# A change to a kernel

A Trainium2 kernel in Tile. Each change is traced through the code before it is run; then its result is given, and at the end why.

## The inputs

From the reference program:

~~~python
D_MODEL = 1024
BATCH = 1
SEQ = 512
DEPTH = 1
CHUNK = 64
GMLP_BLOCK = 128
GMLP_WIDTH = D_MODEL
GMLP_GROUPS = 8
GMLP_GROUP_DIM = GMLP_WIDTH // GMLP_GROUPS
MLSTM_HEADS = 4
MLSTM_HEAD_DIM = 256
MLSTM_WIDTH = MLSTM_HEADS * MLSTM_HEAD_DIM
CONV_K = 4
FFN_DIM = 4 * D_MODEL
EPS = 1e-6
OFF_U = 0
OFF_V = OFF_U + GMLP_WIDTH
OFF_Q = OFF_V + GMLP_WIDTH
OFF_K = OFF_Q + MLSTM_WIDTH
OFF_MV = OFF_K + MLSTM_WIDTH
OFF_O = OFF_MV + MLSTM_WIDTH
OFF_I = OFF_O + MLSTM_WIDTH
OFF_F = OFF_I + MLSTM_HEADS
OFF_GA = OFF_F + MLSTM_HEADS
OFF_GB = OFF_GA + D_MODEL
IN_COLS = OFF_GB + D_MODEL
_first_inputs = first_inputs
_narrow_inputs = first_inputs
DEPTH_2 = 2
HEAD_DIM = 64
A_HEADS = 4
DILATED_PATTERNS = ((128, 1), (512, 4), (2048, 16))
WIN_BLOCK = 64
B_HEADS = 8
MLA_Q_LORA = 384
MLA_KV_LORA = 256
MLA_NOPE = 64
MLA_ROPE = 32
MLA_V = 64
ROPE_THETA = 10000.0
C_HEADS = 4
DIFF_QK = 32
DIFF_V = 64
D_FF = 2816
QUERY_BLOCK = 128
NEG_INF = -1e30
def setup_inputs(seed=0):
    out = dict(first_inputs(seed))
    for name, value in second_inputs(seed + 1).items():
        if name != "x":
            out[name + "_2"] = value
    return out
def setup_inputs(seed=0):
    import zlib
    import numpy as np
    out = dict(_drawn_inputs(seed))
    spreads = {}
    factors = {'conv_b': 6.487,
     'ffn1_norm_2': 8.0,
     'mix_norm_2': 8.0,
     'mla_q_norm_2': 8.0,
     'mla_w_uq_2': 5.788,
     'mla_kv_norm_2': 8.0,
     'diff_lambda_q1_2': 8.0,
     'diff_lambda_k1_2': 8.0,
     'diff_lambda_q2_2': 8.0,
     'diff_lambda_k2_2': 8.0,
     'diff_head_norm_2': 41.789,
     'ffn2_norm_2': 8.0,
     'final_norm_2': 8.061}
    for name, (base, spread) in spreads.items():
        noise = np.random.default_rng([zlib.crc32(name.encode()), seed]).standard_normal(out[name].shape)
        drawn = base * np.exp(spread * noise) if base else spread * noise
        out[name] = __import__('jax').numpy.asarray(drawn.astype(out[name].dtype))
    for name, factor in factors.items():
        out[name] = (out[name] * factor).astype(out[name].dtype)
    return out
~~~

## The kernel

This version passes the check below. Parts that the changes do not touch are left out, as marked.

~~~python
import math
from contextlib import ExitStack
import numpy as np
import concourse.bass as bass
import concourse.tile as tile
from concourse import mybir
from concourse._compat import with_exitstack
F32 = mybir.dt.float32
F32R = mybir.dt.float32r
I32 = mybir.dt.int32
AF = mybir.ActivationFunctionType
ALU = mybir.AluOpType
AX = mybir.AxisListType
PSUM = bass.MemoryType.PSUM
P = 128
T = 512
NT = 4
D = 1024
KT = 8
EPS = 1e-6
NEG = -1e30
PRIO = 0
SLOT = 1032
CYCLE = 1 / 2400.0
FF1 = 4096
FF2 = 2816
NF2 = FF2 // P
PAR = {}
_n = 0
# ... lines 30 to 36 stand in the diff
    _n += _w
NPAR = _n
CST = {}
_n = 0
for _name, _w in [("ident", 128), ("selp", 512), ("mrot", 128), ("g", 896), ("bones", 2), ("inv", 1), ("ph", 1),
                  ("p2h", 1), ("p2l", 1)]:
    CST[_name] = (_n, _n + _w)
# ... lines 44 to 50 left out
for _g in range(8):
    FM1 += [("u", _g), ("ga", _g)]
FM1_AT = {k: i for i, k in enumerate(FM1)}
FM2 = ["aq0", "aq1", "ak0", "ak1", "cq0", "cq1", "cq2", "ckv0", "ckv1", "kpe", "dq0", "dq1", "dk0", "dk1"]
FM2_AT = {k: i for i, k in enumerate(FM2)}
TWO_PI = 2.0 * math.pi
CW1 = 6.28125
CW2 = float(np.float32(np.frombuffer(np.uint32(
    np.frombuffer(np.float32(TWO_PI - CW1).tobytes(), np.uint32)[0] & 0xFFFFF000).tobytes(), np.float32)[0]))
CW3 = float(np.float32(TWO_PI - CW1 - CW2))
MAGIC = 12582912.0
MIX_ORDER = [6, 7, 0, 1, 2, 3, 4, 5]
# ... lines 63 to 68 stand in the diff
class Chain:
    def __init__(self, net, gen):
        self.net, self.gen, self.at, self.done = net, gen, net.t, False
        net.chains.append(self)
        self.run()
    def run(self):
        while not self.done and self.at <= self.net.t:
            self.step()
    def step(self):
        try:
            self.at = self.net.t + next(self.gen)
        except StopIteration:
            self.done = True
            self.net.chains.remove(self)
    def finish(self):
        while not self.done:
            self.step()
def drain(gen):
    while True:
# ... lines 88 to 91 left out
class Net:
    def __init__(self, ctx, tc, a, dbg=None):
# ... lines 94 to 96 left out
        self.cp = pool("const", 1)
# ... lines 98 to 101 left out
        self.ps = pool("psum", 1, space=PSUM)
# ... lines 103 to 106 left out
        par = self.cp.tile([P, NPAR], F32, name="par")
        self.cst, self.parp = cst, par
        self.x = self.cp.tile([P, KT, T], F32, name="x")
        nc.sync.dma_start(out=par, in_=a["par"])
        self.ones = self.cp.tile([P, 2], F32, name="ones")
        nc.gpsimd.memset(self.ones, 1.0)
        self.mhalf = self.cp.tile([P, 8], F32, name="mhalf")
        nc.gpsimd.memset(self.mhalf, -0.5)
    def par(self, name, i=0, n=1):
        s = PAR[name][0] + i
        return self.parp[:, s:s + n]
    def c(self, name):
        s, e = CST[name]
        return self.cst[:, s:e]
    def slot(self, name, dt=F32R):
        return self.big.tile([P, SLOT], dt, name=name, tag="slot")
    def tmp(self, name, dt=F32, n=T):
        t = self.tp.tile([P, T], dt, name=name, tag="tmp")
        return t if n == T else t[:, :n]
    def tiny(self, name, n=8, tag=None, bufs=None):
        return self.sp.tile([P, n], F32, name=name, tag=tag or f"tiny{n}", **({"bufs": bufs} if bufs else {}))
    def spend(self, us):
# ... lines 129 to 134 stand in the diff
    def split(self, hi, lo, src):
        self.nc.scalar.activation(hi, src, AF.Copy)
        self.nc.vector.tensor_tensor(lo, src, hi.bitcast(F32), op=ALU.subtract)
    def split_scaled(self, hi, lo, src, col):
        self.nc.scalar.activation(hi, src, AF.Copy, scale=col)
        self.nc.vector.scalar_tensor_tensor(lo, src, col, hi.bitcast(F32), op0=ALU.mult, op1=ALU.subtract)
    def weights(self, src, nk, n, pool=False):
        nc = self.nc
        f = nk * n
        with self.tc.high_priority(offset=PRIO):
            raw = self.wp.tile([P, 1024], F32, name="raw", tag="raw", bufs=3)
            hi = self.wp.tile([P, 1024], F32R, name="whi", tag="whi", bufs=3)
            lo = self.wp.tile([P, 1024], F32R, name="wlo", tag="wlo", bufs=3)
            self.last_load = nc.sync.dma_start(out=raw[:, :f], in_=src[:, :f])
            nc.scalar.activation(hi[:, :f], raw[:, :f], AF.Copy)
            (nc.gpsimd if pool else nc.vector).tensor_tensor(lo[:, :f], raw[:, :f], hi[:, :f].bitcast(F32), op=ALU.subtract)
        return (hi[:, :f].rearrange("p (k n) -> p k n", k=nk), lo[:, :f].rearrange("p (k n) -> p k n", k=nk))
    def mm3(self, out, ah, al, bh, bl, start, stop):
        mm = self.nc.tensor.matmul
        mm(out, ah, bh, start=start, stop=False)
        mm(out, ah, bl, start=False, stop=False)
        mm(out, al, bh, start=False, stop=stop)
# ... lines 157 to 166 left out
    def act_slots(self, name, nk):
        out = []
        for i in range(nk):
            s = self.slot(f"{name}{i}")[:, :1024].rearrange("p (s t) -> p s t", s=2)
            out.append((s[:, 0], s[:, 1]))
        return out
    def wide(self, name, n, dt=F32R):
        out = []
        for i in range((n + 1) // 2):
            s = self.slot(f"{name}{i}", dt)[:, :1024].rearrange("p (s t) -> p s t", s=2)
            out += [s[:, 0], s[:, 1]]
        return out[:n]
# ... lines 179 to 181 left out
        nc.vector.scalar_tensor_tensor(t, src, scale, rb, op0=ALU.mult, op1=ALU.mult)
        nc.scalar.activation(hi, t, AF.Identity, bias=shift)
        nc.vector.scalar_tensor_tensor(lo, t, shift, hi.bitcast(F32), op0=ALU.add, op1=ALU.subtract)
    def g_rsqrt(self, ss, scale, n, tag=None, eps=EPS):
        nc = self.nc
        ms, y, t = self.tiny("ms"), self.tiny("y", tag=tag), self.tiny("t")
        ms, y, t = ms[:, :n], y[:, :n], t[:, :n]
        nc.vector.tensor_scalar(ms, ss, scale, eps, op0=ALU.mult, op1=ALU.add)
        nc.gpsimd.tensor_tensor(y, ms, self.mhalf[:, :n], op=ALU.pow)
        yield 1.3
        nc.vector.tensor_tensor(t, y, y, op=ALU.mult)
        nc.vector.tensor_tensor(t, t, ms, op=ALU.mult)
        nc.vector.tensor_scalar(t, t, -0.5, 1.5, op0=ALU.mult, op1=ALU.add)
        nc.vector.tensor_tensor(y, y, t, op=ALU.mult)
        return y
    def rsqrt(self, *args, **k):
        return drain(self.g_rsqrt(*args, **k))
    def tok_sum(self, acc, rows=P, what=None, n=1):
        ps = self.bank("small", "toksum")
        what = self.ones[:, 0:1] if what is None else what
        for j in range(NT):
            self.nc.tensor.matmul(ps[:, j * n:(j + 1) * n], acc[:rows, j * P:(j + 1) * P], what[:rows], start=True, stop=True)
        return ps[:, :NT * n]
    def g_bcast(self, f8, name, out=None):
        nc = self.nc
        pt = self.bank("small", "bc_t")
        nc.tensor.transpose(pt[:8, :P], f8, self.c("ident"))
# ... lines 209 to 217 left out
        if out is None:
            out = self.sp.tile([P, T], F32, name=name, tag="rb", bufs=3)
        nc.scalar.activation(out, pb, AF.Copy)
        return out
    def g_bcast4(self, r, name, **k):
        f8 = self.tiny("f8")
# ... lines 224 to 226 left out
        return (yield from self.g_bcast(f8, name, **k))
    def bcast4(self, *args, **k):
        return drain(self.g_bcast4(*args, **k))
    def sq_acc(self, acc, src, first, scale=None):
        nc = self.nc
        if first:
            nc.scalar.activation(acc, src, AF.Square, **({"scale": scale} if scale is not None else {}))
            return
        t = self.tmp("sq")
        nc.scalar.activation(t, src, AF.Square, **({"scale": scale} if scale is not None else {}))
        nc.vector.tensor_tensor(acc, acc, t, op=ALU.add)
    def acc(self, name):
        return self.sp.tile([P, T], F32, name=name, tag="acc", bufs=2)
# ... lines 240 to 334 stand in the diff
        nc.scalar.activation(f, ps[32:36], AF.Identity, bias=self.par("gbf")[:4])
# ... lines 336 to 347 stand in the diff
        mask, b, cc = row("mask"), row("b"), row("cc")
        nc.gpsimd.memset(mask, 1.0)
        nc.gpsimd.memset(mask.rearrange("p (i t) -> p i t", i=NT)[:, :, 0:1], 0.0)
        nc.vector.tensor_tensor_scan(b, mask, lf, 0.0, op0=ALU.mult, op1=ALU.add)
        nc.vector.tensor_tensor(cc, li, b, op=ALU.subtract)
# ... lines 353 to 365 stand in the diff
            off = None
            for i in range(j + 1, NT):
                tot = b[:, i * P - 1:i * P]
                o = self.tiny("off", 1, tag="off", bufs=4)[:4]
                if off is None:
                    nc.vector.tensor_copy(o, tot)
                else:
                    nc.vector.tensor_tensor(o, off, tot, op=ALU.add)
                off = o
# ... lines 375 to 389 stand in the diff
        w = lambda k: self.par("convw", 16 * k + t)
        nc.vector.tensor_scalar(y, ps, w(3), self.par("convb", t), op0=ALU.mult, op1=ALU.add)
        for s in (1, 2, 3):
            nc.vector.scalar_tensor_tensor(y[:, s:], ps[:, :T - s], w(3 - s), y[:, s:], op0=ALU.mult, op1=ALU.add)
        nc.scalar.activation(y, y, AF.Silu)
        self.split(hi, lo, y)
    def fm1(self, key):
# ... lines 397 to 408 stand in the diff
                for k in range(4):
# ... lines 410 to 418 stand in the diff
        identR, caus = cR[:, 0:P], cR[:, P:2 * P]
# ... lines 420 to 426 stand in the diff
            nc.tensor.matmul(pr[:, :P], sel, self.rr[J][:36, J * P:(J + 1) * P], start=True, stop=False)
            nc.tensor.matmul(pr[:, :P], identR, caus, start=False, stop=True)
            if n > P:
# ... lines 430 to 444 stand in the diff
        den = self.tiny("den", 4)
        for I in range(NT):
            po = self.bank("t", "mpv")
            for J in range(I + 1):
                ph, pl = (x[:, (I - J) * P:(I - J + 1) * P] for x in pj[J])
# ... lines 450 to 456 stand in the diff
        d3 = num[:, :, 256:257].rearrange("p i n -> p (i n)")
        em = self.emcol.rearrange("p (j h) -> p h j", h=4)[:, h]
        nc.vector.scalar_tensor_tensor(den, d3, -1.0, d3, op0=ALU.mult, op1=ALU.max)
        nc.vector.tensor_tensor(den, den, em, op=ALU.max)
        nc.vector.reciprocal(den, den)
# ... lines 462 to 491 stand in the diff
        for j in range(NT):
            self.split(vh[:, j, :256], vl[:, j], outs[j])
# ... lines 494 to 521 stand in the diff
            nc.sync.dma_start(out=t, in_=a["lnt"][:, i * 1024:(i + 1) * 1024])
        for i, t in enumerate((ws, bsb)):
            nc.sync.dma_start(out=t, in_=a["wsb"][:, i * 1024:(i + 1) * 1024].rearrange("p (g n) -> p g n", g=8))
        nc.gpsimd.memset(ws[64:, :, 0:64], 0.0)
        v = [self.slot(f"gv{j}", F32)[:, :1024] for j in range(NT)]
        for n in range(4):
# ... lines 528 to 561 stand in the diff
        acc = self.acc("acc1")
        for n in range(KT):
            o = self.bank("g", "wo")
            self.gemm_fm(o, self.weights(a["w1o"][n], KT, P), mg)
            nc.vector.scalar_tensor_tensor(x[:, n], o, mod[:, 16 + n:17 + n], x[:, n], op0=ALU.mult, op1=ALU.add)
            self.sq_acc(acc, x[:, n], n == 0)
        rb = self.bcast4(self.rsqrt(self.tok_sum(acc), 1.0 / D, NT), "rb1")
        xs = self.act_slots("xm", KT)
        s2 = self.tiny("s2", 8)
        nc.vector.scalar_tensor_tensor(s2, mod[:, 32:40], 1.0, self.par("norm2", 0, 8), op0=ALU.add, op1=ALU.mult)
        for k in range(KT):
            self.split_mod(xs[k][0], xs[k][1], x[:, k], rb, s2[:, k:k + 1], mod[:, 24 + k:25 + k])
        acc = [self.acc("acc2"), self.acc("acc3")]
        fgn = self.tiny("fgn", 8, tag="fgn", bufs=1)
        nc.vector.tensor_tensor(fgn, self.par("final1", 0, 8), self.par("ffn1n0", 0, 8), op=ALU.mult)
        for half in range(2):
            hid = self.act_slots("hid", 16)
            for i in range(16):
                o = self.bank("g", "ff1")
                self.gemm_fm(o, self.weights(a["w1a"][16 * half + i], KT, P), xs)
                t = self.tmp("relu")
# ... lines 583 to 596 left out
        def gen():
# ... lines 598 to 604 left out
            rr = yield from self.g_rsqrt(r2, 1.0 / D, NT)
# ... lines 606 to 608 left out
            rb = yield from self.g_bcast4(r, "rbx")
# ... lines 610 to 615 left out
        box.rb = None
# ... lines 617 to 626 left out
    def norm(self, acc, keep=None):
        def gen():
            yield 2.5
            ps = self.tok_sum(acc)
# ... lines 631 to 637 left out
    def ffn(self, xs, norm, which, gain):
        nc, a = self.nc, self.a
        hid = self.act_slots("hid", NF2)
        for i in range(NF2):
# ... lines 642 to 646 left out
            rb = norm.rb
# ... lines 648 to 654 left out
        acc = self.acc("acc")
# ... lines 656 to 662 left out
        return nx, self.norm(acc, keep="rkeep")
# ... lines 664 to 673 left out
        after = nc.vector.tensor_copy(self.posr, pi)
# ... lines 675 to 678 left out
        nc.vector.tensor_scalar(k, ang, 1.0 / TWO_PI, self.c("ph"), op0=ALU.mult, op1=ALU.add)
# ... lines 680 to 692 left out
    def lam(self, l):
        nc = self.nc
        pl = self.par(f"lam{l}", 0, 128).rearrange("p (a b n) -> p a b n", a=2, b=2)
# ... lines 696 to 706 left out
    def mix(self, l, xs, norm, gain):
# ... lines 708 to 710 left out
        mixed, ready = [None] * KT, [False] * KT
# ... lines 712 to 722 left out
        def scaled(key, factor=1.0):
            def done(o):
                t = self.tmp("qf")
                nc.vector.scalar_tensor_tensor(t, o, factor, get(norm, "rb"), op0=ALU.mult, op1=ALU.mult)
                qk = self.act_slots(key, 1)[0]
# ... lines 728 to 731 left out
        def values(name, src):
            def run(us):
                banks = [self.bank("g", name + "a"), self.bank("g", name + "b")]
                outs = [banks[j // 2][:, (j % 2) * 256:(j % 2) * 256 + 256] for j in range(NT)]
# ... lines 736 to 751 left out
        def latent(name, i, n, gn, last):
            def done(o):
# ... lines 754 to 764 left out
        def latent_norm(name, dim):
            yield 1.5
            box = S[name, "norm"]
            ps = self.tok_sum(S[name, "acc"])
# ... lines 769 to 787 left out
        def rotated_key():
            def done(o):
                t = self.tmp("kpt")
                nc.vector.tensor_tensor(t, o, get(norm, "rb"), op=ALU.mult)
# ... lines 792 to 819 left out
        def latent_qk(pr):
            def run(w):
# ... lines 822 to 826 left out
                kk = S["kk"][pr % 2]
# ... lines 828 to 850 left out
        acc = self.acc("acc")
        def output():
            load = lambda n: self.weights(a["w2o"][l, n], KT, P)
            banks, ws = [], [load(0)]
# ... lines 855 to 880 left out
        def filler():
            w = jobs[0][0]()
            for i, (_, run) in enumerate(jobs):
                ahead = jobs[i + 1][0]() if i + 1 < len(jobs) else None
# ... lines 885 to 893 left out
        def need(*keys):
            for k in keys:
                while k not in S:
                    next(fill)
        def slope_dist(h, j):
            bias = self.tmp("bias")
            nc.scalar.activation(bias, self.posr, AF.Abs, bias=self.posc[:, 4 * h + j:4 * h + j + 1], scale=SLOPES[h])
            return bias
        def softmax(p, src, mn, sm, scale):
            nc.scalar.activation(p, src, AF.Exp, bias=mn, scale=scale, accum_out=sm)
        def scores(q, k):
            sc = self.bank("s", "sc")
            self.mm3(sc, *q, *k, True, True)
            self.spend(3 * T * CYCLE)
            return sc
        def rest(st, j, p, values, cols):
            tr = self.bank("t", "ptr")
            for b in range(NT):
                nc.tensor.transpose(tr[:, b * P:(b + 1) * P], p[:, b * P:(b + 1) * P], self.c("ident"))
            self.spend(0.45)
            yield
            if j % 2 == 0:
# ... lines 916 to 923 stand in the diff
                    st["out"] = self.bank("v", "pv")
                vh, vl = values
                o = st["out"][:, (j // 2) * 256:(j // 2) * 256 + 256]
                for b in range(NT):
                    self.mm3(o, vh[b][:, cols], vl[b][:, cols], pt[0][:, b], pt[1][:, b], b == 0, b == NT - 1)
                    self.spend(3 * 256 * CYCLE)
            yield
        def diff_tile(st, h, j):
# ... lines 932 to 936 left out
            if j == 0 and hh == 0:
                S["s0", pr] = self.tiny("s0", 8, tag="s0", bufs=2)
            s0 = S["s0", pr][:, 4 * hh:4 * hh + 4]
            ps, ss = [], [s0[:, j:j + 1], self.tiny("s1", 1, bufs=4)]
            for c in range(2):
                f = slice(64 * hh + 32 * c, 64 * hh + 32 * c + 32)
                sc = scores([t[f, j * P:(j + 1) * P] for t in dq], [t[f] for t in dk])
                p, mn = self.tmp("p"), self.tiny("mn", 1, bufs=4)
                nc.vector.tensor_tensor_reduce(p, sc, bias, 1.0, 3.0e38, op0=ALU.add, op1=ALU.min, accum_out=mn)
# ... lines 946 to 962 left out
        def diff_norm(pr, od, s0):
# ... lines 964 to 966 left out
            st = self.tok_sum(sqd, what=self.c("bones"), n=2)
# ... lines 968 to 983 left out
        def normalise(p, sm):
            rs = self.tiny("rs", 1, bufs=4)
# ... lines 986 to 993 left out
        def dil_tile(st, h, j):
# ... lines 995 to 1000 left out
            sc = scores([t[rows, j * P:(j + 1) * P] for t in S[f"aq{pr}"]], [t[rows] for t in S[f"ak{pr}"]])
# ... lines 1002 to 1011 left out
        def latent_tile(st, h, j):
# ... lines 1013 to 1015 left out
            sc = scores([t[:, j * P:(j + 1) * P] for t in S["qq", pr][hh]], S["kk"][pr % 2][hh])
            p, mn, sm = self.tmp("p"), self.tiny("mn", 1, bufs=4), self.tiny("sm", 1, bufs=4)
            nc.vector.tensor_reduce(mn, sc, axis=AX.X, op=ALU.max, negate=True)
            softmax(p, sc, mn, sm, 1.0)
# ... lines 1020 to 1024 left out
            yield from rest(st, j, p, S["vb"], slice(pr * P, (pr + 1) * P))
            if j == NT - 1:
                keep(st, 2 + pr, hh)
            yield
        kinds = {"d": diff_tile, "a": dil_tile, "m": latent_tile}
        tiles = []
        for name in HEADS.split():
# ... lines 1032 to 1039 stand in the diff
        for _ in fill:
            pass
        self.small = "t"
        return nx, self.norm(acc)
    def run(self):
        nc, a = self.nc, self.a
        mg = self.block1_in()
# ... lines 1047 to 1063 stand in the diff
def _units(w):
    K, N = w.shape
    return w.reshape(K // P, P, N // P, P).transpose(2, 1, 0, 3).reshape(N // P, P, K)
def _fm(v):
    return np.asarray(v).reshape(-1, P).T
def _tm(w, n):
    w = w[:, n * 256:(n + 1) * 256].reshape(2, 4, P, 256)
    return w.transpose(0, 2, 1, 3).reshape(2, P, 1024)
def consts():
    cst = np.zeros((P, NCST), np.float32)
    def put(name, v):
        v = np.asarray(v, np.float32)
        s = CST[name][0]
        cst[:v.shape[0], s:s + v.shape[1]] = v
    put("ident", np.eye(P))
    i = np.arange(P)
    put("mrot", (i[:, None] % 32 == i[None, :] % 32) & (i[:, None] < 64))
    d = np.abs(np.arange(896)[None, :] - 384 - i[:, None])
    mult = (d <= 64).astype(int) + ((d % 4 == 0) & (d <= 256)) + (d % 16 == 0)
    put("g", np.where(mult > 0, -np.log(np.maximum(mult, 1)), -NEG))
# ... lines 1084 to 1091 left out
    put("inv", np.tile(quad, 2)[:, None])
# ... lines 1093 to 1104 left out
def layout(I):
    g = lambda n: np.asarray(I[n])
    A = {}
    A["x"] = g("x")[0].T.reshape(KT, P, T).transpose(1, 0, 2).reshape(P, KT * T)
    par = np.zeros((P, NPAR), np.float32)
    def put(name, v):
        s = PAR[name][0]
        par[:v.shape[0], s:s + v.shape[1]] = v
    put("norm1", _fm(g("norm1_g")[0]))
    put("norm2", _fm(g("norm2_g")[0]))
    put("final1", _fm(g("final_g")))
    for l in range(2):
        put(f"ffn1n{l}", _fm(g("ffn1_norm_2")[l]))
        put(f"mixn{l}", _fm(g("mix_norm_2")[l]))
        put(f"ffn2n{l}", _fm(g("ffn2_norm_2")[l]))
        put(f"qn{l}", _fm(g("mla_q_norm_2")[l]))
        put(f"kvn{l}", _fm(g("mla_kv_norm_2")[l]))
        put(f"dhn{l}", np.tile(g("diff_head_norm_2")[l], 2)[:, None])
        lam = np.concatenate([g(f"diff_lambda_{n}_2")[l] for n in ("q1", "k1", "q2", "k2")])
        put(f"lam{l}", np.broadcast_to(lam, (P, P)))
    put("final2", _fm(g("final_norm_2")))
    put("bada", _fm(g("b_ada")[0]))
    cw = g("conv_w")[0]
# ... lines 1128 to 1141 stand in the diff
    off["gb"] = 7 * D + 8
    gate = np.zeros((D, P), np.float32)
    gate[:, 0:4] = w[:, 6 * D:6 * D + 4]
    gate[:, 32:36] = w[:, 6 * D + 4:6 * D + 8]
    slab = np.concatenate([w[:, off["q"]:off["q"] + 256], w[:, off["k"]:off["k"] + 256], gate], axis=1)
    A["w1s"] = slab.reshape(KT, P, 640)
    A["w1f"] = _units(np.concatenate([w[:, off[n] + P * i:off[n] + P * i + P] for n, i in FM1], axis=1))
    A["w1t"] = np.stack([_tm(w[:, off["mv"]:off["mv"] + D], h) for h in range(4)]
                        + [_tm(w[:, off["v"]:off["v"] + D], n) for n in range(4)])
    A["lnt"] = np.broadcast_to(np.concatenate([g("gmlp_ln_g")[0], g("gmlp_ln_b")[0]]), (P, 2 * D))
    wsT = g("gmlp_ws")[0].transpose(2, 0, 1).reshape(P, 1024)
    A["wsb"] = np.concatenate([wsT, np.broadcast_to(g("gmlp_bs")[0].reshape(1024), (P, 1024))], axis=1)
    A["w1o"] = _units(g("w_out")[0])
    A["w1a"] = _units(g("w_ff1")[0])
    A["w1b"] = _units(g("w_ff2")[0]).reshape(8, P, 2, 2, 1024).transpose(2, 0, 3, 1, 4)
    pos = g("positions_2")[0]
    A["posr"] = np.broadcast_to(pos, (P, T))
    A["posc"] = pos.reshape(NT, P).T
# ... lines 1160 to 1169 left out
    for l in range(2):
# ... lines 1171 to 1182 left out
        kk = ukv[:, :, :, 0].reshape(2, P, 4, 128).transpose(2, 1, 0, 3).reshape(4, P, 256)
# ... lines 1184 to 1206 left out
~~~

## The check

Each version is built for the chip and then run in the instruction-level simulator with its race detector on. The run must end, and the outputs must be finite and agree with the reference within bounds. A version can fail by a data race, a semaphore race, a deadlock, NaN or inf, wrong values, a read of memory that it has not written, or a refusal by the build. The simulator fills memory that was never written with NaN and refuses most reads of bytes that still belong to an earlier tile. Tile gives a tile its slot at its first write; tiles of one tag take their slots in the order in which the code first writes them, while other ready work may be reordered; a deadlock over slots is found when the kernel is built. The race detector takes semaphore waits and drains, with what follows from them, as order. Queue order serves between TensorE's matmuls and transposes, except in the row-tile case below; on another engine it does not order a compute instruction's write after an earlier compute instruction's read, whatever the distance. It also counts as data races, when nothing orders them, two engines on one PSUM bank and 32-partition quadrant, reads included; two matmuls from different row tiles of one tiling mode into one bank and quadrant; and two Pool instructions in which different Q7 cores both read or both write the same 16 partitions, the cores being counted from each operand's start partition. A wait on an engine's compute instruction covers its earlier compute instructions. Most reads of SBUF or PSUM bytes last written under another tensor's name are refused, padding included.

## Change 1, to the kernel above

~~~diff
--- before.py
+++ after.py
@@ -30,7 +30,7 @@
 for _name, _w in [
     ("norm1", 8), ("norm2", 8), ("final1", 8), ("ffn1n0", 8), ("ffn1n1", 8), ("mixn0", 8), ("mixn1", 8),
     ("ffn2n0", 8), ("ffn2n1", 8), ("final2", 8), ("bada", 48), ("convw", 64), ("convb", 16), ("hng", 8),
-    ("c", 8), ("qn0", 3), ("qn1", 3), ("kvn0", 2), ("kvn1", 2), ("dhn0", 1), ("dhn1", 1), ("gbi", 1), ("gbf", 1),
+    ("qn0", 3), ("qn1", 3), ("kvn0", 2), ("kvn1", 2), ("dhn0", 1), ("dhn1", 1), ("gbi", 1), ("gbf", 1),
     ("lam0", 128), ("lam1", 128),
 ]:
     PAR[_name] = (_n, _n + _w)
@@ -63,6 +63,8 @@
 HEADS = "d0 d1 a0 a1 d2 d3 a2 a3 m0 m1 m2 m3 m4 m5 m6 m7"
 PIECE = {"d": 2.5, "a": 2.5, "m": 0.6}
 LAG = 2
+ADA_POOL = range(8)
+ORDERED = {"start": ("PE",), "mix": ()}
 NORM_ENGINE = lambda nc: nc.vector
 LAM_INIT = [0.8 - 0.6 * math.exp(-0.3 * l) for l in range(2)]
 SLOPES = [2.0 ** (-(i + 1)) for i in range(8)]
@@ -129,6 +131,8 @@
         self.t += us
         for c in list(self.chains):
             c.run()
+    def in_order(self, phase):
+        return self.tc.manual_schedule(engines={getattr(mybir.EngineType, e) for e in ORDERED[phase]}) if ORDERED[phase] else ExitStack()
     def bank(self, tag, name):
         tag = self.small if tag == "small" else tag
         return self.ps.tile([P, T], F32, name=name, tag=tag, bufs=self.psb[tag])
@@ -240,95 +244,73 @@
     def start(self):
         nc, a = self.nc, self.a
         x = self.x
-        cact = self.cp.tile([P, 8], F32, name="cact")
-        nc.scalar.activation(cact, self.par("c", 0, 8), AF.Silu)
-        self.cact = cact
+        self.cb = self.slot("cb", F32)[:, :1024]
+        nc.sync.dma_start(out=self.cb, in_=a["c"])
+        nc.scalar.activation(self.cb, self.cb, AF.Silu)
         for i in range(4):
             nc.sync.dma_start(out=x[:, 2 * i:2 * i + 2], in_=a["x"][:, i * 1024:(i + 1) * 1024].rearrange("p (k t) -> p k t", k=2))
         nc.sync.dma_start(out=self.cst[:, :640], in_=a["cst"][:, :640])
+        self.raw = self.cp.tile([P, 48], F32, name="modraw")
+        self.mod = self.cp.tile([P, 48], F32, name="mod")
         acc = self.acc("acc0")
         for k in range(KT):
             self.sq_acc(acc, x[:, k], k == 0)
-        r = self.rsqrt(self.tok_sum(acc), 1.0 / D, NT)
-        rb = self.bcast4(r, "rb0")
-        self.mod = self.cp.tile([P, 48], F32, name="mod")
+        b1 = self.tiny("b1", 8)
+        nc.vector.tensor_scalar(b1, self.par("bada", 8, 8), 1.0, None, op0=ALU.add)
         xs = self.act_slots("xn", KT)
         outs = [self.bank("g", "slab0"), self.bank("g", "slab1"), self.bank("g", "slab2"), self.bank("s", "slab3"), self.bank("s", "slab4")]
         slab = lambda k: self.weights(a["w1s"][k], 5, P, pool=True)
-        aw, ww, ar = {}, {}, {}
+        aw, ww = {}, {}
         for k in range(KT):
-            aw[k] = self.ada_load(k)
+            aw[k] = [self.ada_load(t) for t in (k, 8 + k)]
             if k < 3:
                 ww[k] = slab(k)
         nc.sync.dma_start(out=self.cst[:, 640:], in_=a["cst"][:, 640:])
-        for k in range(2):
-            ar[k] = self.ada_rows(aw[k], 2)
-        self.ada_cols(0, self.ada_sum([ar[0]]))
+        def modulation(k):
+            for t, s in zip((k, 8 + k), aw[k]):
+                self.ada_row(t, s, t >= 8 and k in ADA_POOL)
+            sc1 = self.tiny("sc1", 1, bufs=4)
+            nc.vector.tensor_scalar(self.mod[:, k:k + 1], self.raw[:, k:k + 1], self.par("bada", k), None, op0=ALU.add)
+            nc.vector.tensor_scalar(sc1, self.raw[:, 8 + k:9 + k], b1[:, k:k + 1], self.par("norm1", k), op0=ALU.add, op1=ALU.mult)
+            return sc1
+        sc1 = modulation(0)
+        r = self.rsqrt(self.tok_sum(acc), 1.0 / D, NT)
+        rb = self.bcast4(r, "rb0")
         for k in range(KT):
-            sc1 = self.tiny("sc1", 1, bufs=4)
-            nc.vector.tensor_scalar(sc1, self.mod[:, 8 + k:9 + k], 1.0, self.par("norm1", k), op0=ALU.add, op1=ALU.mult)
             self.split_mod(xs[k][0], xs[k][1], x[:, k], rb, sc1, self.mod[:, k:k + 1])
-            ps = self.ada_sum([ar[k + 1]]) if k + 1 < KT else None
+            if k + 1 < KT:
+                sc1 = modulation(k + 1)
             wh, wl = ww[k] if k < 3 else slab(k)
             for i, o in enumerate(outs):
                 self.mm3(o, wh[:, i], wl[:, i], xs[k][0], xs[k][1], k == 0, k == KT - 1)
-            if k + 1 < KT:
-                self.ada_cols(k + 1, ps)
-            if k + 2 < KT:
-                ar[k + 2] = self.ada_rows(aw[k + 2], 2)
+            self.spend(15 * T * CYCLE)
         self.xs = xs
         return outs
-    def ada_load(self, u):
-        w = []
-        self.ada_raw = []
-        for i in range(2):
-            s = self.slot("ada", F32)[:, :1024].rearrange("p (k n) -> p k n", k=4)
-            self.nc.sync.dma_start(out=s, in_=self.a["ada"][u][:, i * 1024:(i + 1) * 1024].rearrange("p (k n) -> p k n", k=4))
-            w += [s[:, k] for k in range(4)]
-            self.ada_raw.append(s)
-        return w
-    def ada_rows(self, w, pe, acc=None):
-        nc = self.nc
-        acc = self.tmp("ada_acc", n=256) if acc is None else acc
-        for k in range(KT - pe):
-            if k == 0:
-                nc.vector.tensor_scalar(acc, w[k], self.cact[:, k:k + 1], None, op0=ALU.mult)
-            else:
-                nc.vector.scalar_tensor_tensor(acc, w[k], self.cact[:, k:k + 1], acc, op0=ALU.mult, op1=ALU.add)
-        return acc, [(w[k], k) for k in range(KT - pe, KT)]
-    def ada_unit(self, u, acc):
-        tt = self.nc.gpsimd.tensor_tensor
-        self.ada_load(u)
-        a, b = self.ada_raw
-        for i, s in enumerate((a, b)):
-            c = self.cact[:, 4 * i:4 * i + 4].rearrange("p (k n) -> p k n", n=1)
-            tt(s, s, c.to_broadcast([P, 4, 256]), op=ALU.mult)
-        tt(a, a, b, op=ALU.add)
-        tt(a[:, :2], a[:, :2], a[:, 2:], op=ALU.add)
-        tt(acc, a[:, 0], a[:, 1], op=ALU.add)
-        return acc, []
-    def ada_sum(self, units):
-        mm = self.nc.tensor.matmul
-        ps = self.bank("t", "ada_ps")
-        for n, (acc, left) in enumerate(units):
-            for i in range(2):
-                c, o = slice(i * P, (i + 1) * P), ps[:, 2 * n + i:2 * n + i + 1]
-                mm(o, acc[:, c], self.ones[:, 0:1], start=True, stop=not left)
-                for w, k in left:
-                    mm(o, w[:, c], self.cact[:, k:k + 1], start=False, stop=k == KT - 1)
-        return ps
-    def ada_head(self, h, units):
-        t = 16 + 8 * h
-        self.nc.vector.tensor_tensor(self.mod[:, t:t + 8], self.ada_sum(units)[:, :8], self.par("bada", t, 8), op=ALU.add)
-    def ada_cols(self, u, ps):
-        for i, t in enumerate(ada_tiles(u)):
-            self.nc.vector.tensor_tensor(self.mod[:, t:t + 1], ps[:, i:i + 1], self.par("bada", t), op=ALU.add)
-    def gates(self, ps):
+    def ada_load(self, t):
+        s = self.slot("ada", F32)[:, :1024]
+        self.nc.sync.dma_start(out=s, in_=self.a["ada"][t])
+        return s
+    def ada_row(self, t, s, pool):
+        nc = self.nc
+        o = self.raw[:, t:t + 1]
+        if pool:
+            nc.gpsimd.tensor_tensor(s, s, self.cb, op=ALU.mult)
+            nc.scalar.activation(s, s, AF.Copy, accum_out=o)
+        else:
+            nc.vector.tensor_tensor_reduce(s, s, self.cb, 1.0, 0.0, op0=ALU.mult, op1=ALU.add, accum_out=o)
+    def g_ada(self):
+        for t in range(16, 48, 8):
+            for i in range(8):
+                s = self.ada_load(t + i)
+                yield 4.0
+                self.ada_row(t + i, s, True)
+                yield 4.5
+            self.nc.vector.tensor_tensor(self.mod[:, t:t + 8], self.raw[:, t:t + 8], self.par("bada", t, 8), op=ALU.add)
+    def g_gates(self, ps):
         nc = self.nc
         raw = self.slot("c1raw", F32)
         nc.sync.dma_start(out=raw[:, :768], in_=self.a["cst1"])
         self.cR = self.slot("cR")
-        nc.vector.tensor_copy(self.cR[:, :768], raw[:, :768])
         row = lambda name: self.tmp(name)[:4]
         li, f = row("li"), row("f")
         nc.scalar.activation(li, ps[0:4], AF.Identity, bias=self.par("gbi")[:4])
@@ -336,12 +318,14 @@
         e, u, d = row("e"), row("u"), row("d")
         nc.vector.scalar_tensor_tensor(e, f, -1.0, f, op0=ALU.mult, op1=ALU.min)
         nc.scalar.activation(e, e, AF.Exp)
+        yield 2.0
         nc.vector.tensor_scalar(u, e, 1.0, None, op0=ALU.add)
         nc.vector.tensor_scalar(d, u, -1.0, None, op0=ALU.add)
         nc.vector.tensor_tensor(d, e, d, op=ALU.subtract)
         nc.scalar.activation(e, u, AF.Ln)
         nc.vector.reciprocal(u, u)
         nc.vector.tensor_tensor(d, d, u, op=ALU.mult)
+        yield 2.0
         nc.vector.tensor_tensor(e, e, d, op=ALU.add)
         lf = f
         nc.vector.scalar_tensor_tensor(lf, f, 0.0, e, op0=ALU.min, op1=ALU.subtract)
@@ -353,13 +337,24 @@
         b4 = b.rearrange("p (i t) -> p i t", i=NT)
         nc.gpsimd.memset(mask, 0.0)
         nc.gpsimd.tensor_copy(mask.rearrange("p (i t) -> p i t", i=NT)[:, 1:, 0:1], b4[:, :NT - 1, P - 1:P])
+        yield 2.0
         A = row("A")
         nc.vector.tensor_tensor_scan(A, mask, cc, 0.0, op0=ALU.add, op1=ALU.max)
         m = u
         nc.vector.tensor_tensor(m, b, A, op=ALU.add)
-        rr = self.wide("rr", NT)
+        pc = self.bank("t", "cols")
+        for j in range(NT):
+            nc.tensor.transpose(pc[:, 4 * j:4 * j + 4], cc[:, j * P:(j + 1) * P], self.c("ident")[:4, :4])
+            nc.tensor.transpose(pc[:, 16 + 4 * j:20 + 4 * j], m[:, j * P:(j + 1) * P], self.c("ident")[:4, :4])
+        self.rr = rr = self.wide("rr", NT)
         for j in range(0, NT):
             nc.gpsimd.memset(rr[j][:64].bitcast(F32), 0.0)
+        nc.vector.tensor_copy(self.cR[:, :768], raw[:, :768])
+        yield 2.0
+        self.ccol = self.cp.tile([P, 16], F32, name="ccol")
+        self.emcol = self.cp.tile([P, 16], F32, name="emcol")
+        nc.vector.tensor_copy(self.ccol, pc[:, :16])
+        nc.scalar.activation(self.emcol, pc[:, 16:32], AF.Exp, scale=-1.0)
         for j in range(NT):
             R = row("R")
             nc.vector.tensor_scalar(R[:, j * P:], A[:, j * P:], -1.0, None, op0=ALU.mult)
@@ -375,15 +370,7 @@
                 nc.vector.tensor_scalar(R[:, i * P:(i + 1) * P], R[:, i * P:(i + 1) * P], off, None, op0=ALU.add)
             nc.scalar.activation(rr[j][:4, j * P:], R[:, j * P:], AF.Copy)
             nc.vector.tensor_tensor(rr[j][32:36, j * P:], R[:, j * P:], rr[j][:4, j * P:].bitcast(F32), op=ALU.subtract)
-        self.rr = rr
-        pc = self.bank("t", "cols")
-        for j in range(NT):
-            nc.tensor.transpose(pc[:, 4 * j:4 * j + 4], cc[:, j * P:(j + 1) * P], self.c("ident")[:4, :4])
-            nc.tensor.transpose(pc[:, 16 + 4 * j:20 + 4 * j], m[:, j * P:(j + 1) * P], self.c("ident")[:4, :4])
-        self.ccol = self.cp.tile([P, 16], F32, name="ccol")
-        self.emcol = self.cp.tile([P, 16], F32, name="emcol")
-        nc.vector.tensor_copy(self.ccol, pc[:, :16])
-        nc.scalar.activation(self.emcol, pc[:, 16:32], AF.Exp, scale=-1.0)
+            yield 1.5
     def conv(self, ps, t, hi, lo):
         nc = self.nc
         y = self.tmp("conv")
@@ -397,12 +384,10 @@
         out = self.bank("g", f"{key[0]}{key[1]}")
         self.gemm_fm(out, self.weights(self.a["w1f"][FM1_AT[key]], KT, P), self.xs)
         return out
-    def tm_half_banks(self, tag, name):
-        return [self.bank(tag, name + "a"), self.bank(tag, name + "b")]
-    def tm_proj(self, src, tag, name, xs, pool=False):
-        banks = [self.bank("g", name + "a"), self.bank("g", name + "b")]
+    def tm_proj(self, src, tag, name, xs):
+        banks = [self.bank(tag, name + "a"), self.bank(tag, name + "b")]
         outs = [banks[j // 2][:, (j % 2) * 256:(j % 2) * 256 + 256] for j in range(NT)]
-        us = [self.weights(src[i], 4, 256, pool) for i in range(2)]
+        us = [self.weights(src[i], 4, 256) for i in range(2)]
         for j in range(NT):
             for i in range(2):
                 wh, wl = us[i]
@@ -410,9 +395,12 @@
                     xh, xl = xs[4 * i + k]
                     s = slice(j * P, (j + 1) * P)
                     self.mm3(outs[j], xh[:, s], xl[:, s], wh[:, k], wl[:, k], i == 0 and k == 0, i == 1 and k == 3)
+                    self.spend(3 * 256 * CYCLE)
         return outs
-    def mlstm_head(self, h, qk, v):
-        nc = self.nc
+    def g_mlstm(self, h, qk, v, gates):
+        nc = self.nc
+        while not gates.done:
+            yield 0.5
         qs, ks = qk
         vh, vl = v
         cR = self.cR
@@ -420,7 +408,7 @@
         sl = [self.slot(f"pj{i}") for i in range(3)]
         spots = [(sl[0], 0), (sl[1], 0), (sl[2], 0), (sl[2], 512)]
         pj = []
-        for J in range(NT):
+        def decay(J):
             n = T - J * P
             pr = self.bank("v", "decay")
             sel = cR[:36, 2 * P + h * P:2 * P + (h + 1) * P]
@@ -430,15 +418,29 @@
                 nc.tensor.matmul(pr[:, P:n], sel, self.rr[J][:36, (J + 1) * P:], start=True, stop=True)
             w = self.tmp("w")
             nc.scalar.activation(w[:, :n], pr[:, :n], AF.Exp, bias=self.ccol[:, 4 * J + h:4 * J + h + 1])
+            return w
+        def scores(J):
+            n = T - J * P
             sc = self.bank("s", "msc")
             for k in range(2):
                 s = slice(J * P, (J + 1) * P)
                 self.mm3(sc[:, :n], ks[k][0][:, s], ks[k][1][:, s], qs[k][0][:, J * P:], qs[k][1][:, J * P:], k == 0, k == 1)
+            self.t += 6 * n * CYCLE
+            return sc
+        def weigh(J, w, sc):
+            n = T - J * P
             nc.vector.scalar_tensor_tensor(w[:, :n], sc[:, :n], 1.0 / 16.0, w[:, :n], op0=ALU.mult, op1=ALU.mult)
             s, o = spots[J]
             hi, lo = s[:, o:o + n], s[:, o + n:o + 2 * n]
             self.split(hi, lo, w[:, :n])
             pj.append((hi, lo))
+        w, sc = decay(0), scores(0)
+        for J in range(NT):
+            yield 1.3
+            ahead = (decay(J + 1), scores(J + 1)) if J + 1 < NT else None
+            weigh(J, w, sc)
+            if ahead:
+                w, sc = ahead
         num = self.slot("num", F32).rearrange("p (i n) -> p i n", i=NT)
         y = self.slot("my", F32)[:, :1024].rearrange("p (i n) -> p i n", i=NT)
         st = self.tiny("mst", 8, tag="mst", bufs=2).rearrange("p (i n) -> p i n", i=NT)
@@ -450,7 +452,9 @@
                 nc.tensor.matmul(po[:, :258], ph, vh[:, J], start=J == 0, stop=False)
                 nc.tensor.matmul(po[:, :258], pl, vh[:, J], start=False, stop=False)
                 nc.tensor.matmul(po[:, :256], ph, vl[:, J], start=False, stop=J == I)
+                self.t += 3 * 256 * CYCLE
             nc.scalar.activation(num[:, I], po[:, :258], AF.Copy)
+            yield 1.3
             bs = self.sp.tile([P, 6], F32, name="bst", tag="bst", bufs=3)
             nc.vector.bn_stats(bs, num[:, I, :256])
             nc.vector.bn_aggr(st[:, I], bs)
@@ -462,30 +466,32 @@
         var = self.tiny("var", 4)
         nc.vector.tensor_tensor(var, st[:, :, 1:2].rearrange("p i n -> p (i n)"), den, op=ALU.mult)
         nc.vector.tensor_tensor(var, var, den, op=ALU.mult)
-        rs = self.rsqrt(var, 1.0, NT)
+        rs = yield from self.g_rsqrt(var, 1.0, NT)
         nc.vector.tensor_tensor(rs, rs, den, op=ALU.mult)
+        yield 1.3
         for I in range(NT):
             nc.vector.tensor_scalar(y[:, I], num[:, I, :256], st[:, I, 0:1], rs[:, I:I + 1], op0=ALU.subtract, op1=ALU.mult)
+        yield 2.0
         for k in range(2):
             pt = self.bank("s", "myt")
             for I in range(NT):
                 nc.tensor.transpose(pt[:, I * P:(I + 1) * P], y[:, I, k * P:(k + 1) * P], self.c("ident"))
+            self.t += 0.45
+            yield 0.6
             kk = 2 * h + k
+            while kk not in self.gated:
+                yield 0.6
             nc.vector.scalar_tensor_tensor(self.yb[kk], pt, self.par("hng", kk), self.yb[kk], op0=ALU.mult, op1=ALU.mult)
     def ogate(self, kk):
         nc = self.nc
         nc.scalar.activation(self.yb[kk], self.fm1(("o", kk)), AF.Sigmoid)
         t = self.tmp("sgb")
         nc.scalar.activation(t, self.fm1(("gb", kk)), AF.Sigmoid)
-        nc.gpsimd.tensor_tensor(self.yb[kk], self.yb[kk], t, op=ALU.mult)
-    def qk_tiles(self, h):
-        out = []
-        for nm in ("q", "k"):
-            out.append(self.act_slots(nm, 2))
-        return out
+        nc.vector.tensor_tensor(self.yb[kk], self.yb[kk], t, op=ALU.mult)
+        self.gated.add(kk)
     def mv(self, h):
         nc = self.nc
-        outs = self.tm_proj(self.a["w1t"][h], "g", "mv", self.xs)
+        outs = self.tm_proj(self.a["w1t"][h], "t" if h == 0 else "g", "mv", self.xs)
         vh = self.slot("mvh").rearrange("p (j n) -> p j n", j=NT)
         vl = self.slot("mvl")[:, :1024].rearrange("p (j n) -> p j n", j=NT)
         nc.gpsimd.memset(vh[:, :, 256:258].bitcast(F32), 1.0)
@@ -494,28 +500,29 @@
         return vh, vl
     def block1_in(self):
         nc, a = self.nc, self.a
-        slab = self.start()
-        self.yb = self.wide("yb", KT, F32)
-        qk = self.qk_tiles(0)
+        with self.in_order("start"):
+            slab = self.start()
+        self.yb, self.gated = self.wide("yb", KT, F32), set()
+        ada = Chain(self, self.g_ada())
+        qk = [self.act_slots(n, 2) for n in ("q", "k")]
         for i in range(2):
             self.conv(slab[i], i, *qk[0][i])
             self.conv(slab[2 + i], 8 + i, *qk[1][i])
-        self.gates(slab[4])
+        gates = Chain(self, self.g_gates(slab[4]))
+        heads = []
         for h in range(4):
             if h:
-                qk = self.qk_tiles(h)
+                qk = [self.act_slots(n, 2) for n in ("q", "k")]
                 for i in range(2):
                     self.conv(self.fm1(("q", 2 * h + i)), 2 * h + i, *qk[0][i])
+                    if i == 0:
+                        self.ogate(2 * h - 1)
                     self.conv(self.fm1(("k", 2 * h + i)), 8 + 2 * h + i, *qk[1][i])
             v = self.mv(h)
-            for i in range(2):
-                self.ogate(2 * h + i)
-            self.mlstm_head(h, qk, v)
-            if h:
-                self.ada_head(h - 1, ad)
-            acc = self.slot("adacc", F32)[:, :1024].rearrange("p (u n) -> p u n", u=4)
-            ad = [self.ada_unit(8 + 4 * h + u, acc[:, u]) if u % 2 else self.ada_rows(self.ada_load(8 + 4 * h + u), 0, acc[:, u]) for u in range(4)]
-        self.ada_head(3, ad)
+            heads.append(Chain(self, self.g_mlstm(h, qk, v, gates)))
+            self.ogate(2 * h)
+            if h == 3:
+                self.ogate(7)
         lng, lnb = self.slot("lng", F32)[:, :1024], self.slot("lnb", F32)[:, :1024]
         ws, bsb = (self.slot(n, F32)[:, :1024].rearrange("p (g n) -> p g n", g=8) for n in ("ws", "bsb"))
         for i, t in enumerate((lng, lnb)):
@@ -528,34 +535,54 @@
             outs = self.tm_proj(a["w1t"][4 + n], "g", "gv", self.xs)
             for j in range(NT):
                 nc.scalar.activation(v[j][:, n * 256:(n + 1) * 256], outs[j], AF.Gelu_apprx_tanh)
+        for c in heads:
+            c.finish()
+        norm = Chain(self, self.g_layernorm(v, lng, lnb))
+        mg = self.act_slots("mg", KT)
+        mixed = []
+        def mixing(g, u):
+            while not norm.done or (g and not mixed[g - 1].done):
+                yield 0.3
+            pm = self.bank("s", "mix")
+            for j in range(NT):
+                nc.tensor.matmul(pm[:, j * P:(j + 1) * P], v[j][:, g * P:(g + 1) * P], ws[:, g], start=True, stop=True)
+            self.t += 0.9
+            yield 0.4
+            t = self.tmp("ya")
+            nc.vector.tensor_tensor(t.rearrange("p (j t) -> p j t", j=NT), pm.rearrange("p (j t) -> p j t", j=NT),
+                                    bsb[:, g:g + 1].to_broadcast([P, NT, P]), op=ALU.add)
+            nc.vector.tensor_tensor(t, t, u, op=ALU.mult)
+            nc.vector.tensor_tensor(t, t, self.yb[g], op=ALU.add)
+            self.split(mg[g][0], mg[g][1], t)
+        for g in range(8):
+            u = self.tmp("u")
+            nc.scalar.activation(u, self.fm1(("u", g)), AF.Gelu_apprx_tanh)
+            sg = self.tmp("sga")
+            nc.scalar.activation(sg, self.fm1(("ga", g)), AF.Sigmoid)
+            nc.gpsimd.tensor_tensor(u, u, sg, op=ALU.mult)
+            mixed.append(Chain(self, mixing(g, u)))
+        ada.finish()
+        for c in mixed:
+            c.finish()
+        return mg
+    def g_layernorm(self, v, gain, shift):
+        nc = self.nc
         st = self.tiny("gst", 8).rearrange("p (j n) -> p j n", j=NT)
         for j in range(NT):
             bs = self.sp.tile([P, 2, 6], F32, name="gbst", tag="gbst", bufs=2)
             for i in range(2):
                 nc.vector.bn_stats(bs[:, i], v[j][:, i * 512:(i + 1) * 512])
             nc.vector.bn_aggr(st[:, j], bs)
-        rs = self.rsqrt(st[:, :, 1:2].rearrange("p j n -> p (j n)"), 1.0, NT)
+            yield 1.0
+        rs = yield from self.g_rsqrt(st[:, :, 1:2].rearrange("p j n -> p (j n)"), 1.0, NT)
+        yield 1.0
         for j in range(NT):
             nc.vector.tensor_scalar(v[j], v[j], st[:, j, 0:1], rs[:, j:j + 1], op0=ALU.subtract, op1=ALU.mult)
-            nc.vector.tensor_tensor(v[j], v[j], lng, op=ALU.mult)
-            nc.vector.tensor_tensor(v[j], v[j], lnb, op=ALU.add)
-        mg = self.act_slots("mg", KT)
-        for g in range(8):
-            u = self.tmp("u")
-            nc.scalar.activation(u, self.fm1(("u", g)), AF.Gelu_apprx_tanh)
-            sg = self.tmp("sga")
-            nc.scalar.activation(sg, self.fm1(("ga", g)), AF.Sigmoid)
-            nc.gpsimd.tensor_tensor(u, u, sg, op=ALU.mult)
-            pm = self.bank("s", "mix")
-            for j in range(NT):
-                nc.tensor.matmul(pm[:, j * P:(j + 1) * P], v[j][:, g * P:(g + 1) * P], ws[:, g], start=True, stop=True)
-            t = self.tmp("ya")
-            nc.vector.tensor_tensor(t.rearrange("p (j t) -> p j t", j=NT), pm.rearrange("p (j t) -> p j t", j=NT),
-                                    bsb[:, g:g + 1].to_broadcast([P, NT, P]), op=ALU.add)
-            nc.vector.tensor_tensor(t, t, u, op=ALU.mult)
-            nc.vector.tensor_tensor(t, t, self.yb[g], op=ALU.add)
-            self.split(mg[g][0], mg[g][1], t)
-        return mg
+            nc.gpsimd.tensor_tensor(v[j], v[j], gain, op=ALU.mult)
+            yield 1.0
+        for j in range(NT):
+            nc.vector.tensor_tensor(v[j], v[j], shift, op=ALU.add)
+            yield 1.0
     def block1_rest(self, mg):
         nc, a, x = self.nc, self.a, self.x
         mod = self.mod
@@ -916,8 +943,10 @@
                 st["pt"] = self.pt_slot()
             ph, pl = st["pt"]
             s = slice((j % 2) * P, (j % 2 + 1) * P)
-            self.split(ph[:, :, s], pl[:, :, s], tr.rearrange("p (b q) -> p b q", b=NT))
-            pt = st["pt"]
+            pt, t4 = st["pt"], tr.rearrange("p (b q) -> p b q", b=NT)
+            nc.scalar.activation(ph[:, :, s], t4, AF.Copy)
+            yield
+            nc.vector.tensor_tensor(pl[:, :, s], t4, ph[:, :, s].bitcast(F32), op=ALU.subtract)
             yield
             if j % 2:
                 if j == 1:
@@ -1032,8 +1061,8 @@
             st = {}
             tiles += [(name[0], kinds[name[0]](st, int(name[1]), j)) for j in range(NT)]
         n = len(tiles)
-        for t in range(-1, n + 2 + LAG + 1):
-            for lag in (2 + LAG, 1 + LAG, -1, 0, 1, LAG, 1 + LAG):
+        for t in range(-1, n + 3 + LAG + 1):
+            for lag in (3 + LAG, 1 + LAG, -1, 0, 2 + LAG, 1 + LAG, 1, LAG):
                 if 0 <= t - lag < n:
                     next(tiles[t - lag][1])
             pieces(PIECE[tiles[min(max(t, 0), n - 1)][0]])
@@ -1047,17 +1076,14 @@
         xs, norm = self.block1_rest(mg)
         for l in range(2):
             xs, norm = self.ffn(xs, norm, 2 * l, f"mixn{l}")
-            xs, norm = self.mix(l, xs, norm, f"ffn2n{l}")
+            with self.in_order("mix"):
+                xs, norm = self.mix(l, xs, norm, f"ffn2n{l}")
             xs, norm = self.ffn(xs, norm, 2 * l + 1, "ffn1n1" if l == 0 else None)
         norm.finish()
         for n in range(KT):
             t = self.tmp("out")
             nc.vector.scalar_tensor_tensor(t, self.x[:, n], self.par("final2", n), norm.rb, op0=ALU.mult, op1=ALU.mult)
             nc.sync.dma_start(out=a["out"][n], in_=t)
-def ada_tiles(u):
-    if u < 8:
-        return (u, 8 + u)
-    return (16 + 2 * (u - 8), 17 + 2 * (u - 8))
 @with_exitstack
 def body(ctx: ExitStack, tc: tile.TileContext, aps):
     Net(ctx, tc, aps).run()
@@ -1128,14 +1154,13 @@
     put("convw", np.concatenate([_fm(cw[k]) for k in range(4)], axis=1))
     put("convb", _fm(g("conv_b")[0]))
     put("hng", _fm(g("mlstm_hn_g")[0]))
-    put("c", _fm(g("c")[0]))
     gb = g("mlstm_gate_b")[0]
     put("gbi", gb[0][:, None])
     put("gbf", gb[1][:, None])
     A["par"] = par
     A["cst"], A["cst1"] = consts()
-    wa = g("w_ada")[0].reshape(KT, P, 48, P)
-    A["ada"] = np.stack([wa[:, :, list(ada_tiles(u))].transpose(1, 0, 2, 3).reshape(P, 2048) for u in range(24)])
+    A["c"] = np.broadcast_to(g("c")[0], (P, D))
+    A["ada"] = g("w_ada")[0].T.reshape(48, P, D)
     w = g("w_in")[0]
     off = {n: i * D for i, n in enumerate(("u", "v", "q", "k", "mv", "o"))}
     off["ga"] = 6 * D + 8
~~~

### Trace

1. Hunks in order.
- PAR loses "c" (8 columns).
- `ADA_POOL`, `ORDERED` and `in_order` are new.
- `start`: `cact` gives way to a slot `cb`; `modraw`, `b1` (tag tiny8) and `sc1` feed the modulation; PE runs in manual order.
- The ada helpers become `ada_load`, `ada_row`, `g_ada`.
- `gates` becomes the generator `g_gates`: "cols" transposes and `rr` move up, the `cR` copy moves down.
- `tm_proj` takes a bank tag and spends time.
- `mlstm_head` becomes `g_mlstm`, one J of decay/scores ahead.
- `ogate` multiplies on Vector and records `gated`; `mv` uses tag "t" for h=0.
- `block1_in` uses chains; the layernorm becomes `g_layernorm` and the mixing a chain per g.
- `rest` splits hi and lo with an extra yield; the lag list gains an entry.
- Host `c` and `ada` change layout.

2. Layout. `w_ada[0].T.reshape(48, P, D)` puts in row p of tile t the column t*128+p over all 1024 inputs. `cb` holds silu(c) on every partition. The row sum gives modulation element t*128+p, the place `mod[:, t]` held before. `b1` is bada[8:16]+1, and `sc1 = (raw + b1) * norm1` equals (1+scale)*norm1. Columns 8..15 of `mod` are no longer written; printed reads are `mod[:, k]` for k<8 and 16..39. `raw` columns t..t+7 are all written before each `self.mod[:, t:t+8]`. Values agree.

3. Operand legality. `tensor_tensor_reduce(s, s, self.cb, 1.0, 0.0, mult, add, accum_out=o)` has the form of `diff_tile`, with seed 0. The Pool product is on SBUF only, from partition 0. `activation(s, s, AF.Copy, accum_out=o)` uses the accumulator that the Trainium skill describes as adding the fp32 results along the free dimension. Two [P,1] scalars, both fp32, meet the same-dtype rule. Slots are 1032 wide; 1024 used.

4. Does `b1` overfill tag tiny8? It lives across `rsqrt`, which takes `ms`, `y`, `t`: four live. The old layernorm held `gst` with the same three, also four, and passed. By `f8`, `ms` and `t` are finished. Closed by that count.

5. Slots in `start`. First writes run: cb, 16 ada tiles, then xs[0]. An ada tile is freed by its row product, which needs only `cb` and that tile, so a short pool stalls a DMA but closes no cycle. PE order: tok_sum, broadcast, then k=0..7 of 15 matmuls. Each needs xs[k], whose inputs come from Vector, Scalar and Pool work that waits on no later PE instruction. Slab weights k>=3 wait for the "raw/whi/wlo" of k-3, freed by earlier work: "raw" by its Scalar and Pool reads, "whi/wlo" by PE. No cycle. How `manual_schedule` is implemented is unseen.

6. Generators. `spend` runs every chain, so a chain that called `spend` would re-enter itself. `g_mlstm` and `mixing` write `self.t += ...`, and `g_gates`, `g_ada`, `g_layernorm` have no `spend`; `bank`, `tmp`, `slot` do not spend either. Re-entry is excluded.

7. Can `while kk not in self.gated` spin for ever under `finish`? Ogates called: 0; 1, 2; 3, 4; 5, 6, 7. All eight precede `c.finish()`. `gates` is a Chain advanced by spends: 2+2+2+2 plus 4*1.5, about 14 us. `mv(0)` alone spends 32*0.32 = 10.2, and later projections add more. `mixing` waits on `norm.done` and `mixed[g-1]`, appended before the next one is made. Terminates.

8. `g_gates` data. `raw` stays live until the `cR` copy. Decay reads `cR`, `rr` and `ccol` only after `gates.done`. `cc` and `m` exist before the moved transposes. rr rows 0..63 are zeroed before rows 0..3 and 32..35, and decay reads only :36. Rows R, b, A keep their order.

9. Banks of tag "t" during head 0. mva starts at 0 us, mvb at j=2, 5.1 us; "cols" is emitted at about 6 us. With only two "t" banks (the count is in left-out lines), "cols" waits for mva's splits. Those write `mvh`, behind rr and cR in slot order; neither rr's memset nor the cR copy needs "cols". If "cols" came before mvb, its two readers need only fresh const tiles. Both orders drain.

10. Look-ahead in `g_mlstm`. Decay J+1 takes "v" after the Exp of J has read it. Two "s" banks hold sc(J) and sc(J+1); `start` itself holds slab3 and slab4 in "s", so at least two exist. `weigh(J)` depends on no later "s" tile. `pj` is appended in J order. `myt` for kk=2h+1 may hold one bank until ogate(2h+1), which uses "g".

11. Slot cycle between chains? A danger arises if tiles held long, such as lng, ws and gv, are first written before head 3's `num` and `my`. A head needs about 16 us of chain time. After head 3 is made, ogate(6) and ogate(7) pass four projections, each 24 matmuls of 512 columns, about 5.1 us if `gemm_fm` spends that (left out). So `num` and `my` come first in code. `cb` waits on ada rows that run beside everything. For the last mg tiles, `fm1` no longer needs new slots, so xs can drain. The slot count is left out, so this closes on order and not on a sum, with the earlier heads left open.

12. `u` tmps waiting for `norm`: the layernorm takes about 14 us against some 10 us per g, so two or three wait. Their mixing needs one more tmp `ya`. In `g_gates` li, f, e, u, d and later mask, b, cc had the same lives before.

13. `g_layernorm`: Vector normalises, Pool multiplies, Vector adds, each on v[j], with the waits Tile generates. The `memset(ws[64:])` on Pool starts at another partition than the ada products, so some order has to lie between them. Heads are finished before any mixing reads `self.yb[g]`.

14. `rest`. A tile now gets next() at lags -1, 0, 1, 2, 3, 3, 4, 5: eight, against seven before, and one yield was added. The last call is t = n-1+5 = n+4, inside the range that ends at n+5. Does the later PV use the wrong pt? `pt` is a local taken before the new yield. At t=j+5, B of tile j+2 is traced before the PV of tile j+1, so two pt pairs overlap in code; a single buffer would stall the new write until that PV, which needs no later pt. `keep` of j=3 at i0+8 precedes the next head's PV at i0+9.

15. Names. Printed callers of `cact`, `ada_head`, `qk_tiles`, `tm_half_banks` and `ada_tiles` are gone. Const growth is a few hundred bytes at most; no total can be formed.

16. Weighing: no fault follows from the printed lines. The riskiest change is the chain-interleaved slot order under unseen pool sizes (D), then the manual PE order. The riskiest new access is decay's read of `rr`/`cR`, closed by `while not gates.done`. The forecast is a pass.

Verdict before the run: it passes the check (chance of passing: 70 in 100).

### Result

The version passed the check.

## Why change 1 passed

A near version read memory that it had not written, or went out of bounds:

~~~text
RuntimeError: Attempt to read data for sbuf tensor yb1_442 (id: 94) accessed memory that's potentially conflicting with
  - ada_1001 (line 124, id: 183)
~~~

From that version to this one:

~~~diff
--- before.py
+++ after.py
@@ -480,4 +480,6 @@
             yield 0.6
             kk = 2 * h + k
+            while kk not in self.gated:
+                yield 0.6
             nc.vector.scalar_tensor_tensor(self.yb[kk], pt, self.par("hng", kk), self.yb[kk], op0=ALU.mult, op1=ALU.mult)
     def ogate(self, kk):
@@ -487,4 +489,5 @@
         nc.scalar.activation(t, self.fm1(("gb", kk)), AF.Sigmoid)
         nc.vector.tensor_tensor(self.yb[kk], self.yb[kk], t, op=ALU.mult)
+        self.gated.add(kk)
     def mv(self, h):
         nc = self.nc
@@ -500,5 +503,5 @@
         with self.in_order("start"):
             slab = self.start()
-        self.yb = self.wide("yb", KT, F32)
+        self.yb, self.gated = self.wide("yb", KT, F32), set()
         ada = Chain(self, self.g_ada())
         qk = [self.act_slots(n, 2) for n in ("q", "k")]
~~~

The change lets each `g_mlstm` chain advance inside other code's `spend`, so head h can reach its last statement before `ogate` for the same `kk` has been traced. That statement reads and writes `self.yb[kk]`.

`while kk not in self.gated:` holds the chain until `self.gated.add(kk)`, which stands after the sigmoid and the product in `ogate`. The read is therefore traced after its writer, and Tile orders the two.

The near version lacked the loop, the `add` and the set. Its message names `yb1_442`, whose two halves are `yb[2]` and `yb[3]`, against an `ada` tile. `ogate(2)` comes right after head 1's chain is made; `ogate(3)` waits until the next head's first query projection and conv. Likely head 1 read `yb[3]` when only `yb[2]` was written, so those bytes still belonged to the `ada` tile that held the slot before.

The deciding rule is the checker's, as in the message: most reads of bytes last written under another tensor's name are refused, this one among them. In the kernel before the change, straight code protected the place: both `ogate` calls stood before `self.mlstm_head(h, qk, v)`. By the code, the late `ogate` would also have overwritten the product with a bare gate (not run).

On a chip. No chip run of this version is shown, and a pass in the simulator leaves that open.

The trace in hindsight. The forecast was right, but step 7, which decides it, tests "Can `while kk not in self.gated` spin for ever" and, as for its other waits, only whether the wait ends. Its order of `ogate` calls and its 14 and 10.2 us recount correctly, yet no step says that the loop keeps `yb` from being read before it is written. Step 16 names decay's "read of `rr`/`cR`" as the riskiest new access; the near version failed on `yb`.

Step 12's "two or three wait" does not follow from its own figures. The layernorm's yields sum to 14.3 us and a `g` takes 10.24, so one `u` waits, given that `gemm_fm` spends its time in small parts. Its last sentence is off as well: `cc` and `u` (as `m`) now end at the transposes before the `R` loop, where before they lived past it.

Steps 5, 9, 11 and 14 rest on unseen pool sizes, `manual_schedule`, `gemm_fm` or tile yields; the pass settles their deadlock doubts for the checker.

To carry over. When straight code becomes generators advanced from other code's time steps, check for each tile that a generator reads that its writer has been traced before the generator starts, or that some line makes it wait until the writer has been traced, besides checking that the wait ends.
